# A change to a kernel

A Trainium2 kernel in raw Bass. Each change is traced through the code before it is run; then its result is given, and at the end why.

## The inputs

From the reference program:

~~~python
D_MODEL = 1024
BATCH = 1
SEQ = 512
DEPTH = 1
EPS = 1e-6
NEG_INF = -1e30
FORCE_SCORE = 1e4
N_BRANCH = 3
GMLP_WIDTH = 1024
GMLP_GROUPS = 4
GMLP_GROUP_DIM = GMLP_WIDTH // GMLP_GROUPS
GMLP_CHUNK = 128
NSA_HEADS = 16
NSA_KV_GROUPS = 4
NSA_HEAD_DIM = 64
NSA_HPG = NSA_HEADS // NSA_KV_GROUPS
NSA_Q_WIDTH = NSA_HEADS * NSA_HEAD_DIM
NSA_KV_WIDTH = NSA_KV_GROUPS * NSA_HEAD_DIM
CMP_BLOCK = 32
CMP_STRIDE = 16
CMP_HIDDEN = 256
SEL_BLOCK = 64
SEL_TOP_N = 16
WINDOW = 512
NSA_Q_CHUNK = 64
RNN_WIDTH = 1024
RNN_HEADS = 16
RNN_HEAD_DIM = RNN_WIDTH // RNN_HEADS
CONV_WIDTH = 4
LRU_C = 8.0
D_FF = -(-8 * D_MODEL // (3 * 256)) * 256
IN_SPLITS = (GMLP_WIDTH, GMLP_WIDTH, NSA_Q_WIDTH, 6 * NSA_KV_WIDTH, N_BRANCH * NSA_HEADS, RNN_WIDTH, RNN_WIDTH, N_BRANCH * D_MODEL)
D_IN = sum(IN_SPLITS)
DEPTH_2 = 2
HEAD_DIM = 64
N_HEADS_A = 8
N_HEADS_B = 8
N_KV_HEADS_B = 2
DILATED_BRANCHES = ((128, 1), (512, 4), (2048, 16))
WINDOW_B = 128
REL_BUCKETS = 32
RWKV_HEAD = 64
def setup_inputs(seed=0):
    out = dict(first_inputs(seed))
    for name, value in second_inputs(seed + 1).items():
        if name != "x":
            out[name + "_2"] = value
    return out
def setup_inputs(seed=0):
    import zlib
    import numpy as np
    out = dict(_drawn_inputs(seed))
    spreads = {}
    factors = {'gmlp_ln_b': 2.707,
     'nsa_pe_k': 8.0,
     'rnn_ba': 4.947,
     'rnn_bx': 3.595,
     'attn_sink_2': 8.0,
     'rk_gn_w_2': 2.744,
     'rk_gn_b_2': 6.57,
     'rk_w1_2': 6.127,
     'rk_w2_2': 5.954}
    for name, (base, spread) in spreads.items():
        noise = np.random.default_rng([zlib.crc32(name.encode()), seed]).standard_normal(out[name].shape)
        drawn = base * np.exp(spread * noise) if base else spread * noise
        out[name] = __import__('jax').numpy.asarray(drawn.astype(out[name].dtype))
    for name, factor in factors.items():
        out[name] = (out[name] * factor).astype(out[name].dtype)
    return out
~~~

## The kernel

This version passes the check below. Parts that the changes do not touch are left out, as marked.

~~~python
import math
from contextlib import ExitStack
import numpy as np
import concourse.bass as bass
from concourse import mybir
F32 = mybir.dt.float32
F32R = mybir.dt.float32r
ALU = mybir.AluOpType
ACT = mybir.ActivationFunctionType
AX = mybir.AxisListType
P = 128
S = 512
D = 1024
NB = D // P
QT = S // P
PIECE = 2048
ROOM = 53200
RING = 3
# ... lines 19 to 22 left out
NFF = DFF // P
MLP = 4096
NMLP = MLP // P
NH = 16
NCMP = 31
CH = 64
# ... lines 29 to 47 left out
class Engine:
    def __init__(self, sem):
        self.sem, self.count, self.queue, self.met = sem, 0, [], {}
    def wait(self, *tokens):
        for t in tokens:
            if t is None:
                continue
            if isinstance(t, list):
                self.wait(*t)
            elif self.met.get(id(t[0]), 0) < t[1]:
                self.met[id(t[0])] = t[1]
                self.queue.append(lambda e, t=t: e.wait_ge(t[0], t[1]))
    def do(self, fn, *tokens):
        self.wait(*tokens)
        self.count += 1
        self.queue.append(lambda e: fn(e).then_inc(self.sem, 1))
        return (self.sem, self.count)
    def quiet(self, fn, *tokens):
        self.wait(*tokens)
        self.queue.append(fn)
    def dma(self, out, in_, sem, value, *tokens):
        self.wait(*tokens)
        self.queue.append(lambda e: e.dma_start(out, in_).then_inc(sem, 16))
        return (sem, value)
    def now(self):
        return (self.sem, self.count)
class Core:
    pass
def program(nc, I, out, dbg=None):
    stop = dbg["stop"] if dbg else None
    with ExitStack() as ctx:
        names = iter(range(10 ** 6))
        def semaphore(name):
            return ctx.enter_context(nc.semaphore(f"{name}{next(names)}"))
        psum = [ctx.enter_context(nc.psum_tensor(f"bank{i}", [P, 512], F32)) for i in range(8)]
# ... lines 83 to 85 left out
        def region(level, size, *splits):
# ... lines 87 to 89 left out
            pairs, used = [], sum(lv[2] for lv in levels)
            for n in splits:
                pairs.append([sub.enter_context(nc.sbuf_tensor(f"{part}{next(names)}", [P, n], F32R))
# ... lines 93 to 98 left out
            levels.append((sub, sub.enter_context(nc.sbuf_tensor(f"arena{next(names)}", [P, size], F32)), own + size, size))
            top[0] = 0
            return pairs
        def alloc(n):
            arena, size = levels[-1][1], levels[-1][3]
            a = arena[:, top[0]:top[0] + n]
            top[0] += n
            assert top[0] <= size, (top[0], size)
            return a
        def alloc3(a, b):
            return alloc(a * b).rearrange("p (a b) -> p a b", b=b)
        def barrier():
            tokens = [e.now() for e in (pe, act, dve, pool)]
            for e in (pe, act, dve, pool):
                e.wait(tokens)
# ... lines 114 to 120 left out
        slots = [ring_t[:, i * PIECE:(i + 1) * PIECE] for i in range(RING)]
        slot_sem = [semaphore("w") for _ in range(RING)]
# ... lines 123 to 126 left out
        state = {"issued": 0, "at": 0, "off": 0, "freed": 0,
                 "limit": [name for name, _, _ in pieces].index("w_ro")}
        def issue(token):
# ... lines 130 to 133 left out
            sp.dma(slots[i % RING][:, 0:n], I[name][:, a:a + n], slot_sem[i % RING], 0, token)
            state["issued"] += 1
        def take(name, n):
            i = state["at"]
            assert pieces[i][0] == name and state["off"] + n <= pieces[i][2], (name, pieces[i])
            assert i < state["issued"], "the ring is too small"
            ap = slots[i % RING][:, state["off"]:state["off"] + n]
            token = (slot_sem[i % RING], 16 * (i // RING + 1))
            state["off"] += n
            if state["off"] == pieces[i][2]:
                state["at"] += 1
                state["off"] = 0
            return ap, token
        def release(token):
            while state["freed"] < state["at"] and state["issued"] < state["limit"]:
                issue(token)
                state["freed"] += 1
        def resume():
            state["limit"] = len(pieces) + RING
            release([e.now() for e in (pe, act, dve, pool)])
        for _ in range(RING):
            issue(None)
        bank_free = [None] * 8
        turn = [0]
        def bank():
            i = turn[0] % ROT
            turn[0] += 1
            return i, psum[i], bank_free[i]
        def mm(out_, lhsT, rhs, start, stop_, last, *tokens):
            if last:
                return pe.do(lambda e: e.matmul(out_, lhsT, rhs, start=start, stop=stop_, skip_group_check=True), *tokens)
            return pe.quiet(lambda e: e.matmul(out_, lhsT, rhs, start=start, stop=stop_, skip_group_check=True), *tokens)
        def tr(out_, in_, ident_, last, *tokens):
            if last:
                return pe.do(lambda e: e.transpose(out_, in_, ident_), *tokens)
            return pe.quiet(lambda e: e.transpose(out_, in_, ident_), *tokens)
        def gemm(name, nblocks, kt, rhs, rhs_token, evac):
            for nb in range(nblocks):
                i, ps, free = bank()
                for k in range(kt):
                    w, wt = take(name, P)
                    t = mm(ps[:, :], w, rhs(k), k == 0, k == kt - 1, k == kt - 1, free, wt, rhs_token)
# ... lines 176 to 185 stand in the diff
            j = halves["at"] % 3
# ... lines 187 to 199 stand in the diff
                i, ps, free = bank()
                for k in range(kt):
                    if n % 8 == 0:
                        got, hi, lo, wt, j = halves["ready"].pop(0)
                        assert got == name, (got, name)
                    c = slice((n % 8) * P, (n % 8 + 1) * P)
                    xh, xl = parts(k)
                    mm(ps[:, :], hi[:, c], xh, k == 0, False, False, free, wt, rhs_token(k))
                    mm(ps[:, :], hi[:, c], xl, False, False, False)
                    last = k == kt - 1 or n % 8 == 7 or (each is not None and nb == nblocks - 1)
                    t = mm(ps[:, :], lo[:, c], xh, False, k == kt - 1, last)
                    if each is not None and nb == nblocks - 1:
                        each[k] = t
                    if n % 8 == 7:
                        halves["free"][j] = t
                        if k < kt - 1:
                            split_weights()
                    n += 1
                bank_free[i] = evac(nb, ps, t)
                if n % 8 == 0:
                    split_weights()
        def gemm_tokens_split(name, sets, parts, x_token, evac):
            for n in range(sets):
                banks = [bank() for _ in range(QT)]
                toks = []
                for k in range(NB):
                    if k % 2 == 0:
                        got, hi, lo, wt, j = halves["ready"].pop(0)
                        assert got == name, (got, name)
                    c = slice((k % 2) * 512, (k % 2) * 512 + 512)
                    for qt, (i, ps, free) in enumerate(banks):
                        xh, xl = (p[:, qt * P:(qt + 1) * P] for p in parts(k))
                        mm(ps[:, :], xh, hi[:, c], k == 0, False, False, free, wt, x_token(k))
                        mm(ps[:, :], xh, lo[:, c], False, False, False)
                        t = mm(ps[:, :], xl, hi[:, c], False, k == NB - 1, k == NB - 1 or (k % 2 == 1 and qt == QT - 1))
                        if k == NB - 1:
                            toks.append(t)
                    if k % 2 == 1:
                        halves["free"][j] = t
                        if k < NB - 1:
                            split_weights()
                for qt, (i, ps, free) in enumerate(banks):
                    bank_free[i] = evac(n, qt, ps, toks[qt])
                split_weights()
        vec_t = alloc(NVEC)
        vec, at = {}, 0
        for name, n in VECS:
            vec[name] = vec_t[:, at:at + n]
            at += n
        ident = alloc(P)
        tri = alloc(P)
        ones = alloc(P)
        bd = alloc(P)
        bdm = alloc(P)
        eps = alloc(4)
        c_tok = load([(vec_t, I["vecs"][:, :]), (ident, I["ident"][:, :]), (tri, I["tri"][:, :]), (bd, I["bd"][:, :])])
        k1 = pool.do(lambda e: e.memset(ones, 1.0 / D))
        k2 = pool.do(lambda e: e.memset(eps[:, 0:1], EPS))
        k2 = pool.do(lambda e: e.memset(eps[:, 1:2], GN_EPS))
        k3 = dve.do(lambda e: e.tensor_scalar(bdm, bd, 1.0 / CH, None, ALU.mult), c_tok)
        xT = alloc3(NB, S)
        x_tok = load([(xT, I["xT"].rearrange("(k p) t -> p k t", p=P))])
# ... lines 262 to 280 stand in the diff
                                                                 ALU.mult, ALU.mult), tok)
            return t
        def normed_split(src, gain, raw, parts, r, tok):
            out_ = []
# ... lines 285 to 304 stand in the diff
            return eng.do(lambda e: e.tensor_copy(dst, src), *tokens)
        def turns(nb):
            return act if nb % 2 else dve
        def stopped(name, ap):
            if stop == name:
                barrier()
                shape = dbg["out"]
                s = semaphore("dbg")
                sp.dma(shape, ap, s, 16, [e.now() for e in (pe, act, dve, pool)])
                sp.wait((s, 16))
                return True
            return False
        def emit():
            with nc.Block() as block:
                for e, reg in ((sp, block.sync), (pool, block.gpsimd), (act, block.scalar),
                               (pe, block.tensor), (dve, block.vector)):
# ... lines 321 to 324 left out
        T = Core()
        T.pe = pe
        T.act = act
        T.dve = dve
        T.pool = pool
        T.sp = sp
        T.vec = vec
        T.I = I
        T.alloc = alloc
        T.alloc3 = alloc3
        T.bank = bank
        T.mm = mm
        T.tr = tr
        T.gemm = gemm
        T.take = take
        T.release = release
        T.resume = resume
        T.ring_t = ring_t
        T.copy = copy
        T.psum = psum
        T.bank_free = bank_free
        T.xT = xT
        T.ident = ident
        T.top = top
        T.rstd_of = rstd_of
        T.normed = normed
        T.add_normed = add_normed
        T.load = load
        T.barrier = barrier
        T.stopped = stopped
        T.state = state
        T.eps = eps
        T.tri = tri
        T.turns = turns
        T.base = 0
        T.region = region
        T.splitting = splitting
        T.gemm_split = gemm_split
        T.split = split
# ... lines 364 to 369 stand in the diff
        T.ones = ones
        layer1(T)
        if state.get("stopped"):
            emit()
            return
        attention2(T)
# ... lines 376 to 382 left out
        t = [pe.now(), act.now(), dve.now(), pool.now()]
        s = semaphore("out")
        sp.dma(out.rearrange("(k p) t -> p k t", p=P), xT, s, 16, t)
        sp.wait((s, 16))
        assert state["at"] == len(pieces)
        emit()
def both(*parts):
    parts = list(parts)
    while parts:
        for q in list(parts):
            if next(q, parts) is parts:
                parts.remove(q)
def layer1(g):
    pe, act, dve, pool, vec, I = g.pe, g.act, g.dve, g.pool, g.vec, g.I
    alloc, alloc3, bank, mm, tr, gemm, take, release = g.alloc, g.alloc3, g.bank, g.mm, g.tr, g.gemm, g.take, g.release
    copy, psum, bank_free, xT, ident, top = g.copy, g.psum, g.bank_free, g.xT, g.ident, g.top
    hs, = g.region(1, 3 * NB * S, NB * S)
    yA, yB, yC = alloc3(NB, S), alloc3(NB, S), alloc3(NB, S)
    def part(parts, k):
# ... lines 402 to 415 stand in the diff
                    (wsT, I["wsT"].rearrange("p (a b) -> p a b", b=P)), (bsB, I["bs"][0, :].partition_broadcast(P).rearrange("p (a b) -> p a b", b=P))])
    w_tok = pool.do(lambda e: e.affine_select(out=wsT, in_=wsT, compare_op=ALU.is_ge, fill=0.0, base=0,
# ... lines 418 to 427 stand in the diff
        b = act.do(lambda e: e.activation(st[:, qt, 2:3], st[:, qt, 1:2], ACT.Sqrt, scale=1.0 / D, bias=g.eps[:, 0:1]), b)
        b = dve.do(lambda e: e.reciprocal(st[:, qt, 3:4], st[:, qt, 2:3]), b)
        b = dve.do(lambda e: e.scalar_tensor_tensor(V[:, qt, :], V[:, qt, :], st[:, qt, 3:4], lng, ALU.mult, ALU.mult), b, l_tok)
        return dve.do(lambda e: e.tensor_tensor(V[:, qt, :], V[:, qt, :], lnb, ALU.add), b)
    ln_tok = [ln(qt) for qt in range(QT)]
    uT = alloc3(NB, S)
    g.gemm_split("w_u", NB, NB, lambda k: part(hs, k), lambda k: None,
         lambda nb, ps, t: act.do(lambda e: e.activation(uT[:, nb, :], ps[:, :], ACT.Gelu_apprx_tanh), t))
    u_tok = act.now()
    for fb in range(NB):
        i, ps, free = bank()
# ... lines 439 to 441 left out
        a = dve.do(lambda e, fb=fb, ps=ps: e.tensor_tensor(
            yA[:, fb, :].rearrange("p (n t) -> p n t", t=P), ps[:, :].rearrange("p (n t) -> p n t", t=P),
            bsB[:, fb // 2, :].unsqueeze(1).broadcast_to((P, QT, P)), ALU.add), t, u_tok)
        bank_free[i] = a
        dve.do(lambda e, fb=fb: e.tensor_tensor(yA[:, fb, :], yA[:, fb, :], uT[:, fb, :], ALU.mult), a)
# ... lines 447 to 452 left out
    ks, kw = (alloc(8 * S).rearrange("p (h g s) -> p h g s", h=2, g=4) for _ in range(2))
# ... lines 454 to 459 left out
    slots, gws = g.region(3, None, 3 * 1024, NB * 48)
    gw, gT = yB[:, 0, 0:NB * 48], yB[:, 1, :]
    gw_tok = g.load([(gw, I["w_gate"][:, :])])
    g.splitting(slots, "w_q", "w_kv", "w_vt")
# ... lines 464 to 466 left out
    def kv_evac(nb, ps, t):
        eng = act if nb % 2 else dve
        what, half = nb // 2, nb % 2
        for gi in range(2):
            grp = 2 * half + gi
            src = ps[64 * gi:64 * gi + 64, :]
            if what < 2:
                dst = (kc2, vc2)[what]
                t2 = copy(eng, dst[0:64, grp, :], src, t)
                t2 = copy(eng, dst[64:128, grp, 0:S - 1], src[:, 1:S], t)
            else:
                dst = (ks, kw)[what - 2]
# ... lines 479 to 485 left out
    i, ps, free = bank()
# ... lines 487 to 492 left out
    bank_free[i] = t = copy(dve, gT[0:48, :], ps[0:48, :], t)
    i, ps, free = bank()
    for qt in range(QT):
        t = tr(ps[:, qt * 48:qt * 48 + 48], gT[0:48, qt * P:(qt + 1) * P], ident[0:48, 0:48], qt == QT - 1, free, t)
    bank_free[i] = act.do(lambda e, ps=ps: e.activation(gat, ps[:, 0:192].rearrange("p (a b) -> p a b", b=48), ACT.Sigmoid), t)
# ... lines 498 to 506 left out
    for kind in range(2):
        src = (kc2, vc2)[kind]
        for hb in range(2):
# ... lines 510 to 520 left out
            bank_free[i] = act.do(lambda e, ps=ps, c=c: e.activation(hid[:, c, 0:124], ps[:, 0:124], ACT.Gelu_apprx_tanh,
                                                                     bias=peb[:, c:c + 1]), a)
    h2 = act.now()
    i, ps, free = bank()
# ... lines 525 to 527 left out
    bank_free[i] = copy(dve, kc[64:128, :], ps[0:64, 0:124], t)
    i, ps, free = bank()
# ... lines 530 to 533 left out
    bank_free[i] = kc_tok = copy(dve, vcS[0:NCMP, :, :], ps[0:NCMP, 0:256].rearrange("p (a b) -> p a b", b=64), t)
# ... lines 535 to 541 left out
    for qt in range(QT):
# ... lines 543 to 569 left out
    def scores(h, br, buf):
        K = (ks, kw)[br][:, h % 2, h // 4, :]
        tiles = []
        for qt in range(QT):
# ... lines 574 to 578 left out
        for qt, n, i, ps, t, m in tiles:
            dve.do(lambda e, ps=ps, qt=qt: e.tensor_tensor(ps[:, qt * P:(qt + 1) * P], ps[:, qt * P:(qt + 1) * P],
                                                           g.tri, ALU.add), t)
            dve.wait(dve.now(), Pb_free[buf])
            maxima.append(dve.do(lambda e, ps=ps, n=n, m=m: e.tensor_reduce(m[:, 0:1], ps[:, 0:n], AX.X, ALU.max, negate=True)))
        done = []
        for (qt, n, i, ps, t, m), a in zip(tiles, maxima):
# ... lines 586 to 594 left out
        for qt in range(QT):
# ... lines 596 to 617 left out
        i, ps, free = bank()
        for qt in range(QT):
# ... lines 620 to 622 left out
        bank_free[i] = c = copy(dve, PT[j][0:NCMP, :], ps[0:NCMP, :], t, PT_free[j])
# ... lines 624 to 626 left out
    ready = {0: weights(*jobs[0], 0, exps[0])}
    o_free = [None, None]
    for n, (h, br) in enumerate(jobs):
# ... lines 630 to 637 left out
        last = values(h, br, n % 3, ready[n], o)
# ... lines 639 to 644 left out
    slots, = g.region(2, None, 3 * 1024)
# ... lines 646 to 658 left out
    for dst, name in ((bda, "rnn_wa"), (bdx, "rnn_wx")):
# ... lines 660 to 694 left out
    for nb in range(NB):
        for w, dst, bias in ((bda, rr, "rnn_ba"), (bdx, ii, "rnn_bx")):
# ... lines 697 to 702 left out
    def decays(blocks):
        for nb in blocks:
# ... lines 705 to 707 left out
            sq = a2[nb % 2]
# ... lines 709 to 711 left out
    def scans():
        for nb in range(NB):
            b = act.do(lambda e, nb=nb: e.activation(ii[:, nb, :], ii[:, nb, :], ACT.Sqrt, scale=-1.0), tk[nb])
            a = dve.do(lambda e, nb=nb: e.tensor_tensor(xc[:, nb, :], xc[:, nb, :], ii[:, nb, :], ALU.mult), b)
            scan_tok[nb] = dve.do(lambda e, nb=nb: e.tensor_tensor_scan(ii[:, nb, :], rr[:, nb, :], xc[:, nb, :], 0.0, ALU.mult, ALU.add), a)
# ... lines 717 to 731 left out
    slots, ys = g.region(2, None, 3 * 1024, NB * S)
    x_tok = g.load([(xT, I["xT"].rearrange("(k p) t -> p k t", p=P))])
    mg = alloc3(NB, S)
    r = alloc(S)
    gt = [alloc(S) for _ in range(2)]
    gt_free = [None, None]
    tt = alloc(S)
    g.splitting(slots, "w_mb0", "w_mb1", "w_mb2", "w_o")
    def split_all(src, parts, *tokens):
        return [g.split(src[:, k, :], *(p[:, k * S:(k + 1) * S] for p in parts), *tokens) for k in range(NB)]
    y_tok = split_all(yA, ys)
    m_tok = [None] * NB
    for c in range(3):
# ... lines 745 to 749 left out
        def add(n, ps, t):
            q = gt[n % 2]
            if c == 0:
                m_tok[n] = a = gt_free[n % 2] = dve.do(lambda e: e.tensor_tensor(mg[:, n, :], ps[:, :], q, ALU.mult), t, got["s"])
                return a
            b = gt_free[n % 2] = dve.do(lambda e: e.tensor_tensor(tt, ps[:, :], q, ALU.mult), t, got["s"], dve.now())
            m_tok[n] = dve.do(lambda e: e.tensor_tensor(mg[:, n, :], mg[:, n, :], tt, ALU.add), b, m_tok[n])
            return b
        used = [None] * NB
        for nb in range(NB):
            g.gemm_split(f"w_mb{c}", 1, NB, lambda k: part(hs, k), lambda k: None, lambda _, ps, t: gate(nb, ps, t))
            g.gemm_split(f"w_mb{c}", 1, NB, lambda k: part(ys, k), lambda k: y_tok[k], lambda _, ps, t: add(nb, ps, t),
                         used if nb == NB - 1 else None)
        src = (yB, yC, mg)[c]
# ... lines 764 to 773 stand in the diff
        return
    g.barrier()
    half = NFF // 2
    slots, hs, prs = g.region(1, None, 3 * 1024, NB * S, half * S)
    fo = alloc3(NB, S)
    r = alloc(S)
# ... lines 780 to 787 stand in the diff
        free = pe.now()
        first = []
        def gate(n, ps, t):
            nb = n // 2
            q, x = sg[nb % 2], px[nb % 2]
            if n % 2 == 0:
                a = act.do(lambda e: e.activation(q, ps[:, :], ACT.Silu), t, used[nb % 2])
                first[:] = [a]
                return a
            a = dve.do(lambda e: e.tensor_tensor(x, ps[:, :], q, ALU.mult), t, first)
            pr_tok[nb] = used[nb % 2] = g.split(x, *(p[:, nb * S:(nb + 1) * S] for p in prs), a, free)
# ... lines 799 to 806 stand in the diff
        return
    g.barrier()
def mlp(g, layer):
    act, dve, pe = g.act, g.dve, g.pe
    half = NMLP // 2
    slots, hs, hids = g.region(1, None, 3 * 1024, NB * S, half * S)
    fo = g.alloc3(NB, S)
    r = g.alloc(S)
# ... lines 815 to 822 stand in the diff
        hid_tok = [None] * half
        free = pe.now()
        def evac(nb, ps, t):
            q, x = relu[nb % 2], square[nb % 2]
            a = act.do(lambda e: e.activation(q, ps[:, :], ACT.Relu), t, used[nb % 2])
            b = dve.do(lambda e: e.tensor_tensor(x, q, q, ALU.mult), a)
            hid_tok[nb] = used[nb % 2] = g.split(x, *(p[:, nb * S:(nb + 1) * S] for p in hids), b, free)
# ... lines 830 to 837 stand in the diff
    alloc, alloc3, bank, mm, tr, gemm, take, release = g.alloc, g.alloc3, g.bank, g.mm, g.tr, g.gemm, g.take, g.release
    copy, psum, bank_free, xT, ident, top = g.copy, g.psum, g.bank_free, g.xT, g.ident, g.top
    g.region(1, 2 * NB * S + 12 * S + QT * S + QT * P + 8)
    oT = alloc3(NB, S)
    qT = alloc3(NB, S)
    kT = alloc(8 * S).rearrange("p (h g s) -> p h g s", h=2, g=4)
    kb = alloc(4 * S).rearrange("p (h g s) -> p h g s", h=2, g=2)
    for q in (kT, kb):
        pool.do(lambda e, q=q: e.memset(q[0:64, 1], 0.0))
        pool.do(lambda e, q=q: e.memset(q[64:128, 0], 0.0))
# ... lines 848 to 850 left out
    slots, hs = g.region(2, None, 3 * 1024, NB * S)
# ... lines 852 to 857 left out
    for half in range(2):
        i, ps, free = bank()
        t = mm(ps[0:16, :], tab[0:32, :], oh[0:32, half * 512:half * 512 + 512], True, True, True, free, ld)
        bank_free[i] = b_tok = copy(dve, bv[0:16, half * 512:half * 512 + 512], ps[0:16, :], t)
# ... lines 862 to 864 left out
    t = g.rstd_of(xT, r)
    g.splitting(slots, "w_a2")
    h_tok = g.normed_split(xT, vec["norm_g"][:, 0:8], hT, hs, r, t)
    def evac(nb, ps, t):
        eng = act if nb % 2 else dve
        if nb < 8:
            return (act.do(lambda e: e.activation(qT[:, nb, :], ps[:, :], ACT.Copy, scale=0.125), t) if nb % 2 else
                    dve.do(lambda e: e.tensor_scalar(qT[:, nb, :], ps[:, :], 0.125, None, ALU.mult), t))
        if nb < 12:
            copy(eng, kT[0:64, 0, nb - 8, :], ps[0:64, :], t)
            return copy(eng, kT[64:128, 1, nb - 8, :], ps[64:128, :], t)
        for gi in range(2):
            for c in range(2):
                t2 = copy(eng, kb[64 * c:64 * c + 64, c, gi, :], ps[64 * gi:64 * gi + 64, :], t)
        return t2
    g.gemm_split("w_a2", 13, NB, lambda k: [p[:, k * S:(k + 1) * S] for p in hs], lambda k: h_tok[k], evac)
    vbw = [take("w_vb", P) for _ in range(NB)]
    i, ps, free = bank()
    for qt in range(QT):
# ... lines 884 to 887 left out
    bank_free[i] = copy(dve, VB, ps[:, :].rearrange("p (a b) -> p a b", b=P), t)
    ws = [take("w_va", 512) for _ in range(NB)]
    for qt in range(QT):
        i, ps, free = bank()
        for k in range(NB):
            t = mm(ps[:, :], hT[:, k, qt * P:(qt + 1) * P], ws[k][0], k == 0, k == NB - 1, k == NB - 1, free, ws[k][1])
        bank_free[i] = copy(g.turns(qt), VA[:, qt, :], ps[:, :], t)
# ... lines 895 to 899 left out
    bt_sem = [g.semaphore("bt") for _ in range(3)]
# ... lines 901 to 910 left out
    def bias(h):
        b = BT[h % 3]
        sc = I["scratch"]
        src = bass.AP(tensor=sc.tensor, offset=sc.offset + h * 1024, ap=[[1, P], [1, 896]])
        pool.dma(b, src, bt_sem[h % 3], 0, BT_free[h % 3], bv_tok)
        return pool.do(lambda e: e.tensor_tensor(b, b, mA if h < 8 else mB, ALU.add), (bt_sem[h % 3], 16 * (h // 3 + 1)), mk)
# ... lines 917 to 921 left out
        for qt in range(QT):
# ... lines 923 to 935 left out
        for qt, pb in tiles:
# ... lines 937 to 940 left out
    def weights(h, buf, b):
# ... lines 942 to 946 left out
        for qt in range(QT):
            pb = Pb[buf][:, qt, slice(*keys(h, qt))]
            out.append(dve.do(lambda e, pb=pb, qt=qt: e.tensor_scalar(pb, pb, m[:, 4, qt:qt + 1], None, ALU.mult), a))
        return out
    def values(h, buf, tok, o, free_o):
        b0 = 64 * (h % 2)
        tiles = []
        def take_tile(kt, j, a0, a1, c):
            V = VA[:, kt, h * 64:h * 64 + 64] if h < 8 else VB[:, kt, (h - 8) // 4 * 64:(h - 8) // 4 * 64 + 64]
            PT_free[j] = last[0] = mm(o[b0:b0 + 64, a0:a1], V, PT[j][:, a0:a1], kt == 0, kt == QT - 1, True, c,
                                      free_o if kt == 0 else None)
        for kt in range(QT):
            qs = [qt for qt in range(QT) if keys(h, qt)[0] <= kt * P < keys(h, qt)[1]]
            a0, a1 = qs[0] * P, (qs[-1] + 1) * P
            i, ps, free = bank()
            for qt in qs:
                t = tr(ps[:, qt * P:(qt + 1) * P], Pb[buf][:, qt, kt * P:(kt + 1) * P], ident, qt == qs[-1], free, tok)
            j = n_pt[0] % NPT
            n_pt[0] += 1
            bank_free[i] = c = copy(act, PT[j][:, a0:a1], ps[:, a0:a1], t, PT_free[j])
            tiles.append((kt, j, a0, a1, c))
            if kt == QT - 1:
                Pb_free[buf] = t
# ... lines 970 to 973 left out
    exps, last = {}, [None]
    for h in range(2):
        both(scores(h, h % 3))
    ready = {0: weights(0, 0, exps[0])}
    bias_tok.append(bias(2))
    o_free = [None, None]
    for h in range(NH):
        if h + 1 < NH:
            ready[h + 1] = weights(h + 1, (h + 1) % 3, exps[h + 1])
        if h + 3 < NH:
            bias_tok.append(bias(h + 3))
        o = psum[6 + (h // 2) % 2]
        both(scores(h + 2, (h + 2) % 3) if h + 2 < NH else iter(()),
             values(h, h % 3, ready[h], o, o_free[(h // 2) % 2] if h % 2 == 0 else None))
        if h % 2 == 1:
            o_free[(h // 2) % 2] = o_tok = copy(act, oT[:, h // 2, :], o[:, :], last[0])
    if g.stopped("oT", oT):
        g.state["stopped"] = True
        return
# ... lines 993 to 1003 stand in the diff
        return
    g.barrier()
    mlp(g, 0)
    if g.stopped("x4", xT):
        g.state["stopped"] = True
        return
    g.barrier()
def rwkv(g):
    g.region(1, 3 * NB * S + 6 * S)
    pe, act, dve, pool, vec, I = g.pe, g.act, g.dve, g.pool, g.vec, g.I
    alloc, alloc3, bank, mm, tr, gemm = g.alloc, g.alloc3, g.bank, g.mm, g.tr, g.gemm
    copy, psum, bank_free, xT, ident, top = g.copy, g.psum, g.bank_free, g.xT, g.ident, g.top
# ... lines 1016 to 1019 left out
        pool.do(lambda e, q=q: e.memset(q[0:64, 1, :], 0.0))
        pool.do(lambda e, q=q: e.memset(q[64:128, 0, :], 0.0))
    x_sem = g.semaphore("kept")
    x_tok = pool.dma(I["kept_x"].rearrange("(k p) t -> p k t", p=P), xT, x_sem, 16)
    slots, mix = g.region(2, None, 3 * 1024, NB * S)
    hT = alloc3(NB, S + 2)
    r, own = alloc(S), alloc(48)
    raw = [alloc(S) for _ in range(2)]
    raw_free = [None, None]
    mp, mn = vec["mu_prev"], vec["mu_next"]
    g.splitting(slots, "w_rw", "w_ra", "w_rg1", "w_rr", "w_rk", "w_rv")
    z_tok = pool.do(lambda e: e.memset(hT[:, :, 0:1], 0.0), pool.now())
    z_tok = pool.do(lambda e: e.memset(hT[:, :, S + 1:S + 2], 0.0), z_tok)
    a = dve.do(lambda e: e.tensor_tensor(own, mp, mn, ALU.add))
    own_tok = dve.do(lambda e: e.tensor_scalar(own, own, -1.0, 1.0, ALU.mult, ALU.add), a)
    t = g.rstd_of(xT, r)
    h_tok = g.normed(xT, vec["norm_g"][:, 32:40], hT[:, :, 1:S + 1], r, t)
    used = [None] * NB
    def mixed(c):
        out = []
        for k in range(NB):
            m, q = 8 * c + k, raw[k % 2]
            a = act.do(lambda e, k=k, m=m, q=q: e.activation(q, hT[:, k, 1:S + 1], ACT.Copy, scale=own[:, m:m + 1]),
                       h_tok, z_tok, own_tok, raw_free[k % 2])
            a = dve.do(lambda e, k=k, m=m, q=q: e.scalar_tensor_tensor(q, hT[:, k, 0:S], mp[:, m:m + 1], q, ALU.mult, ALU.add), a)
            a = dve.do(lambda e, k=k, m=m, q=q: e.scalar_tensor_tensor(q, hT[:, k, 2:S + 2], mn[:, m:m + 1], q, ALU.mult, ALU.add), a)
            raw_free[k % 2] = t = g.split(q, *(p[:, k * S:(k + 1) * S] for p in mix), a, used[k])
            out.append(t)
        return out
    def halves(dst, ps, f, t):
        act.do(lambda e: e.activation(dst[0:64, 0, :], ps[0:64, :], f), t)
        return act.do(lambda e: e.activation(dst[64:128, 1, :], ps[64:128, :], f), t)
    for c, name, nblocks, evac in (
# ... lines 1053 to 1059 left out
        used = [None] * NB
# ... lines 1061 to 1089 left out
    for q in (pe, act, dve, pool):
        q.wait(x_tok)
    for q in [Sb, LT, MK, g.ring_t]:
        pool.do(lambda e, q=q: e.memset(q, 0.0))
    for b in sets:
        pool.do(lambda e, b=b: e.memset(b.SAV[0:64], 0.0))
    dve.do(lambda e: e.tensor_scalar(omka, vec_k, -1.0, 1.0, ALU.mult, ALU.add))
    w2_sem = [g.semaphore("w2") for _ in range(3)]
    g.barrier()
    for e in (pe, act, dve, pool):
        e.wait(ld)
    engines = (pe, act, dve, pool)
# ... lines 1102 to 1106 left out
        i, ps, free = bank()
        t = mm(ps[:, :], g.bd, t1, True, True, True, free, s)
        bank_free[i] = s = act.do(lambda e, ps=ps: e.activation(t2, ps[:, :], ACT.Sqrt), t)
# ... lines 1110 to 1117 left out
    def begin(*stages):
        for e in engines:
            e.wait(*(done.get(q) for q in stages))
# ... lines 1121 to 1125 left out
    def head(n):
# ... lines 1127 to 1136 left out
        i, ps, free = bank()
        t = mm(ps[:, :], w2[:, 0, :], tw[:, d, :], True, True, True, free, w2_tok)
        bank_free[i] = s1 = act.do(lambda e, ps=ps: e.activation(sg, ps[:, :], ACT.Sigmoid, bias=vec["w0"][:, 8 * d + b:8 * d + b + 1]), t)
        i, ps, free = bank()
        t = mm(ps[:, :], w2[:, 1, :], ta[:, d, :], True, True, True, free)
        bank_free[i] = s2 = act.do(lambda e, ps=ps: e.activation(aa, ps[:, :], ACT.Sigmoid, bias=vec["a0"][:, 8 * d + b:8 * d + b + 1]), t)
        yield
        st = -1 if d else 1
        a = dve.do(lambda e: e.tensor_tensor_scan(cs[:, ::st], rm, sg[:, ::st], 0.0, ALU.mult, ALU.add), s1)
        last = chunks(cs)[:, :, 0:1] if d else chunks(cs)[:, :, CH - 1:CH]
# ... lines 1147 to 1156 left out
        for hh in range(2):
            half = slice(64 * hh, 64 * hh + 64)
# ... lines 1159 to 1164 left out
        for hh in range(2):
            half = slice(64 * hh, 64 * hh + 64)
# ... lines 1167 to 1175 left out
        i, ps, free = bank()
        t = mm(ps[:, :], g.bd, t2, True, True, True, free, c)
        bank_free[i] = dve.do(lambda e, ps=ps: e.tensor_tensor(bons[n % 4], vT[:, b, :], ps[:, :], ALU.mult), t)
        end(("head", n))
    def middle(n):
# ... lines 1181 to 1184 left out
        for q in range(4):
# ... lines 1186 to 1192 left out
            for hh in range(2):
                half = slice(64 * hh, 64 * hh + 64)
# ... lines 1195 to 1256 left out
        for q in range(2):
# ... lines 1258 to 1263 left out
            for hh in range(2):
                half = slice(64 * hh, 64 * hh + 64)
# ... lines 1266 to 1315 left out
    def tail(n):
        b, d = n // 2, n % 2
        O, w2 = psum[6 + n % 2], w2_of(b)
        begin(("advance", n), ("tail", n - 1), ("head", n))
        a = copy(dve, oS, O[:, :])
        t = mm(O[:, :], g.bdm, oS, True, True, True, a)
        yield
        a = dve.do(lambda e: e.tensor_tensor(oS, oS, O[:, :], ALU.subtract), t)
        s = act.do(lambda e: e.activation(q1, oS, ACT.Square), a)
# ... lines 1325 to 1327 left out
        s = act.do(lambda e: e.activation(q2, O[:, :], ACT.Sqrt, bias=g.eps[:, 1:2]), t)
        yield
        for q in range(4):
            cols = slice(q * P, (q + 1) * P)
            r = dve.do(lambda e, cols=cols: e.reciprocal(q2[:, cols], q2[:, cols]), s)
            yield
        a = dve.do(lambda e: e.tensor_tensor(oS, oS, q2, ALU.mult), r)
        a = dve.do(lambda e: e.tensor_scalar(oS, oS, vec["gn_w"][:, b:b + 1], vec["gn_b"][:, b:b + 1], ALU.mult, ALU.add), a)
        t = mm(O[:, :], w2[:, 2 + d, :], tg[:, d, :], True, True, True, s)
        yield
        a = pool.do(lambda e: e.tensor_tensor(oS, oS, bons[n % 4], ALU.add), a)
# ... lines 1339 to 1341 left out
        else:
            a = dve.do(lambda e: e.tensor_tensor(oS, oS, O[:, :], ALU.mult), a, t)
            pool.do(lambda e: e.tensor_tensor(rT[:, b, :], ysum, oS, ALU.add), a)
        end(("tail", n))
    stages = ((advance, 0, 24), (tail, -1, 20), (head, 2, 14), (middle, 1, 36))
    for n in range(-2, 17):
# ... lines 1348 to 1353 left out
        for q in running:
            for _ in q[0]:
                pass
    yT = rT
    g.barrier()
    g.resume()
    g.barrier()
    if g.stopped("y6", yT):
        g.state["stopped"] = True
        return
# ... lines 1364 to 1375 stand in the diff
        return
    g.barrier()
    mlp(g, 1)
def _fm(w):
    k, n = w.shape
    return np.ascontiguousarray(w.reshape(k // P, P, n // P, P).transpose(1, 2, 0, 3).reshape(P, -1))
def _tm(w):
# ... lines 1383 to 1387 left out
    nb, me = 16, 8
# ... lines 1389 to 1391 left out
def _constants():
# ... lines 1393 to 1397 left out
    c["bd"] = np.kron(np.eye(2), np.ones((64, 64))).astype(f)
# ... lines 1399 to 1418 left out
def _layout(x):
    a = {n: np.asarray(v) for n, v in x.items()}
    o = _constants()
    o["xT"] = np.ascontiguousarray(a["x"][0].T)
# ... lines 1423 to 1434 left out
    for c in range(3):
        parts = [_fm(mg[:, c * D:(c + 1) * D]).reshape(P, NB, 1024), _fm(br[c]).reshape(P, NB, 1024)]
# ... lines 1437 to 1448 left out
    for layer in range(2):
        for j in range(2):
            half = slice(j * MLP // 2, (j + 1) * MLP // 2)
# ... lines 1452 to 1466 left out
    src = {"g_pre_mix": "g_pre_mix", "g_post_mix": "g_post_mix", "g_pre_ffn": "g_pre_ffn", "g_post_ffn": "g_post_ffn",
# ... lines 1468 to 1473 left out
def kernel(**inputs):
# ... lines 1475 to 1478 left out
    I = {n: nc.dram_tensor(f"in_{n}", a.shape, mybir.dt.from_np(a.dtype), kind="ExternalInput").ap()
         for n, a in arrays.items()}
    I["kept_x"] = nc.dram_tensor("kept_x", (D, S), F32, kind="Internal").ap()
    I["scratch"] = nc.dram_tensor("scratch", (16, 1024), F32, kind="Internal").ap()
# ... lines 1483 to 1486 left out
~~~

## The check

Each version is built for the chip and then run in the instruction-level simulator with its race detector on. The run must end, and the outputs must be finite and agree with the reference within bounds. A version can fail by a data race, a semaphore race, a deadlock, NaN or inf, wrong values, a read of memory that it has not written, or a refusal by the build. The simulator fills memory that was never written with NaN and refuses most reads of bytes that still belong to an earlier tile.

## Change 1, to the kernel above

~~~diff
--- before.py
+++ after.py
@@ -176,10 +176,10 @@
                 release(t)
                 bank_free[i] = evac(nb, ps, t)
         halves = {"names": (), "ready": [], "at": 0, "slots": None, "free": [None] * 3}
-        def split(src, hi, lo, *tokens):
+        def split(src, hi, lo, *tokens, low=dve):
             a = act.do(lambda e: e.activation(hi, src, ACT.Copy), *tokens)
-            return [a, dve.do(lambda e: e.tensor_tensor(lo, src, hi.bitcast(F32), ALU.subtract), a)]
-        def split_weights():
+            return [a, low.do(lambda e: e.tensor_tensor(lo, src, hi.bitcast(F32), ALU.subtract), a)]
+        def split_weights(low=dve):
             i = state["at"]
             if i >= len(pieces) or pieces[i][0] not in halves["names"]:
                 return
@@ -187,13 +187,14 @@
             halves["at"] += 1
             raw, wt = take(pieces[i][0], 1024)
             hi, lo = (q[:, j * 1024:(j + 1) * 1024] for q in halves["slots"])
-            t = split(raw, hi, lo, wt, halves["free"][j])
+            t = split(raw, hi, lo, wt, halves["free"][j], low=low)
             release(t)
             halves["ready"].append((pieces[i][0], hi, lo, t, j))
         def splitting(slots, *names_):
             halves.update(names=names_, slots=slots, free=[None] * 3)
+            pool.wait(pool.now())
             for _ in range(3):
-                split_weights()
+                split_weights(pool)
         def gemm_split(name, nblocks, kt, parts, rhs_token, evac, each=None):
             n = 0
             for nb in range(nblocks):
@@ -262,19 +263,31 @@
         region(1, None)
         for e in (pe, act, dve, pool):
             e.wait(c_tok, k1, k2, k3, x_tok)
+        class Squares:
+            def __init__(self):
+                self.buf, self.used, self.n, self.last = [alloc(S) for _ in range(2)], [None, None], 0, None
+            def add(self, block, *tokens):
+                q = self.buf[self.n % 2]
+                t = act.do(lambda e: e.activation(q, block, ACT.Square), self.used[self.n % 2], *tokens)
+                self.product()
+                self.last = (q, self.n, t)
+                self.n += 1
+            def product(self):
+                if self.last:
+                    q, n, t = self.last
+                    self.used[n % 2] = self.token = mm(psum[6][:, :], ones, q, n == 0, n == NB - 1, True, bank_free[6], t)
+            def rstd(self, dst):
+                assert self.n == NB
+                self.product()
+                bank_free[6] = a = act.do(lambda e: e.activation(dst, psum[6][:, :], ACT.Sqrt, bias=eps[:, 0:1]), self.token)
+                return dve.do(lambda e: e.reciprocal(dst, dst), a)
         def rstd_of(src, dst, *tokens):
             mark = top[0]
-            sq = [alloc(S) for _ in range(2)]
-            used = [None, None]
-            i, ps, free = bank()
+            sums = Squares()
             for k in range(NB):
-                q = sq[k % 2]
-                t = act.do(lambda e, q=q, k=k: e.activation(q, src[:, k, :], ACT.Square), used[k % 2], *tokens)
-                used[k % 2] = m = mm(ps[:, :], ones, q, k == 0, k == NB - 1, True, free, t)
-            a = act.do(lambda e: e.activation(dst, ps[:, :], ACT.Sqrt, bias=eps[:, 0:1]), m)
-            bank_free[i] = a
+                sums.add(src[:, k, :], *tokens)
             top[0] = mark
-            return dve.do(lambda e: e.reciprocal(dst, dst), a)
+            return sums.rstd(dst)
         def normed(src, gain, dst, r, tok):
             for k in range(NB):
                 t = dve.do(lambda e, k=k: e.scalar_tensor_tensor(dst[:, k, :], src[:, k, :], gain[:, k:k + 1], r,
@@ -285,20 +298,28 @@
             for k in range(NB):
                 t = dve.do(lambda e, k=k: e.scalar_tensor_tensor(raw[:, k, :], src[:, k, :], gain[:, k:k + 1], r,
                                                                  ALU.mult, ALU.mult), tok)
-                out_.append(split(raw[:, k, :], *(p[:, k * S:(k + 1) * S] for p in parts), t))
+                out_.append(split(raw[:, k, :], *(p[:, k * S:(k + 1) * S] for p in parts), t, low=pool if k % 2 else dve))
             return out_
-        def gather(fo, j):
+        def squared(dst, sums):
+            def evac(nb, ps, t):
+                a = copy(turns(nb), dst[:, nb, :], ps[:, :], t)
+                sums.add(dst[:, nb, :], a)
+                return a
+            return evac
+        def gather(fo, j, sums):
             def evac(nb, ps, t):
                 if j == 0:
                     return copy(turns(nb), fo[:, nb, :], ps[:, :], t, act.now(), dve.now())
-                return dve.do(lambda e: e.tensor_tensor(fo[:, nb, :], fo[:, nb, :], ps[:, :], ALU.add), t, act.now())
+                a = dve.do(lambda e: e.tensor_tensor(fo[:, nb, :], fo[:, nb, :], ps[:, :], ALU.add), t, act.now())
+                sums.add(fo[:, nb, :], a)
+                return a
             return evac
         def add_normed(src, gain, r, tok):
             for k in range(NB):
                 t = dve.do(lambda e, k=k: e.scalar_tensor_tensor(src[:, k, :], src[:, k, :], gain[:, k:k + 1], r,
                                                                  ALU.mult, ALU.mult), tok)
-                t = pool.do(lambda e, k=k: e.tensor_tensor(xT[:, k, :], xT[:, k, :], src[:, k, :], ALU.add), t)
-            return t
+                adder = dve if k % 3 == 1 or k == NB - 1 else pool
+                adder.do(lambda e, k=k: e.tensor_tensor(xT[:, k, :], xT[:, k, :], src[:, k, :], ALU.add), t)
         def copy(eng, dst, src, *tokens):
             if eng is act:
                 return act.do(lambda e: e.activation(dst, src, ACT.Copy), *tokens)
@@ -364,6 +385,8 @@
         T.gemm_tokens_split = gemm_tokens_split
         T.normed_split = normed_split
         T.gather = gather
+        T.squared = squared
+        T.Squares = Squares
         T.semaphore = semaphore
         T.bd = bd
         T.bdm = bdm
@@ -402,14 +425,14 @@
         return [p[:, k * S:(k + 1) * S] for p in parts]
     slots, = g.region(2, None, 3 * 1024)
     r = alloc(S)
+    t = g.rstd_of(xT, r)
     g.splitting(slots, "w_v", "w_u")
-    t = g.rstd_of(xT, r)
     h_tok = g.normed_split(xT, vec["g_pre_mix"], yB, hs, r, t)
     V = alloc3(QT, D)
     lng, lnb = alloc(D), alloc(D)
     wsT = alloc3(4, P)
     bsB = alloc3(4, P)
-    sums = alloc(QT * 2)
+    row_sums = alloc(QT * 2)
     st = alloc(QT * 4).rearrange("p (a b) -> p a b", b=4)
     sqs = yA[:, 0:2, :].rearrange("p a b -> p (a b)")
     l_tok = g.load([(lng, I["ln_g"][0, :].partition_broadcast(P)), (lnb, I["ln_b"][0, :].partition_broadcast(P)),
@@ -418,10 +441,10 @@
                                               pattern=[[0, 4], [1, P]], channel_multiplier=-1), l_tok)
     g.gemm_tokens_split("w_v", 2, lambda k: part(hs, k), lambda k: h_tok[k], lambda half, qt, ps, t: act.do(
         lambda e: e.activation(V[:, qt, half * 512:half * 512 + 512], ps[:, :], ACT.Gelu_apprx_tanh,
-                               accum_out=sums[:, 2 * qt + half:2 * qt + half + 1]), t))
+                               accum_out=row_sums[:, 2 * qt + half:2 * qt + half + 1]), t))
     v_tok = act.now()
     def ln(qt):
-        a = dve.do(lambda e: e.tensor_tensor(st[:, qt, 0:1], sums[:, 2 * qt:2 * qt + 1], sums[:, 2 * qt + 1:2 * qt + 2], ALU.add), v_tok)
+        a = dve.do(lambda e: e.tensor_tensor(st[:, qt, 0:1], row_sums[:, 2 * qt:2 * qt + 1], row_sums[:, 2 * qt + 1:2 * qt + 2], ALU.add), v_tok)
         a = dve.do(lambda e: e.tensor_scalar(st[:, qt, 0:1], st[:, qt, 0:1], 1.0 / D, None, ALU.mult), a)
         a = dve.do(lambda e: e.tensor_scalar(V[:, qt, :], V[:, qt, :], st[:, qt, 0:1], None, ALU.subtract), a)
         b = act.do(lambda e: e.activation(sqs, V[:, qt, :], ACT.Square, accum_out=st[:, qt, 1:2]), a)
@@ -764,10 +787,13 @@
         y_tok = [g.split(src[:, k, :], *part(ys, k), used[k], m_tok[k] if c == 2 else None) for k in range(NB)]
     mo = yA
     top[0] = NB * S + S
+    act.wait(dve.now())
+    sums = g.Squares()
     g.gemm_split("w_o", NB, NB, lambda k: part(ys, k), lambda k: y_tok[k],
-                 lambda nb, ps, t: copy(g.turns(nb), mo[:, nb, :], ps[:, :], t))
+                 g.squared(mo, sums))
     pool.wait(x_tok)
-    t = g.rstd_of(mo, r, act.now(), dve.now())
+    dve.wait(x_tok)
+    t = sums.rstd(r)
     x_tok = g.add_normed(mo, vec["g_post_mix"], r, t)
     if g.stopped("x1", xT):
         g.state["stopped"] = True
@@ -780,8 +806,9 @@
     sg = [alloc(S) for _ in range(2)]
     px = [alloc(S) for _ in range(2)]
     used = [None, None]
+    sums = g.Squares()
+    t = g.rstd_of(xT, r)
     g.splitting(slots, "w_fi0", "w_fo0", "w_fi1", "w_fo1")
-    t = g.rstd_of(xT, r)
     h_tok = g.normed_split(xT, vec["g_pre_ffn"], fo, hs, r, t)
     for j in range(2):
         pr_tok = [None] * half
@@ -799,8 +826,8 @@
             return a
         g.gemm_split(f"w_fi{j}", 2 * half, NB, lambda k: [p[:, k * S:(k + 1) * S] for p in hs], lambda k: h_tok[k], gate)
         g.gemm_split(f"w_fo{j}", NB, half, lambda k: [p[:, k * S:(k + 1) * S] for p in prs], lambda k: pr_tok[k],
-                     g.gather(fo, j))
-    t = g.rstd_of(fo, r, act.now(), dve.now())
+                     g.gather(fo, j, sums))
+    t = sums.rstd(r)
     g.add_normed(fo, vec["g_post_ffn"], r, t)
     if g.stopped("x2", xT):
         g.state["stopped"] = True
@@ -815,8 +842,9 @@
     relu = [g.alloc(S) for _ in range(2)]
     square = [g.alloc(S) for _ in range(2)]
     used = [None, None]
+    sums = g.Squares()
+    t = g.rstd_of(g.xT, r)
     g.splitting(slots, *(f"w_m{a}{layer}{b}" for a in (1, 2) for b in range(2)))
-    t = g.rstd_of(g.xT, r)
     gain = g.vec["norm_g"]
     h_tok = g.normed_split(g.xT, gain[:, 32 * layer + 16:32 * layer + 24], fo, hs, r, t)
     for j in range(2):
@@ -830,8 +858,8 @@
             return a
         g.gemm_split(f"w_m1{layer}{j}", half, NB, lambda k: [p[:, k * S:(k + 1) * S] for p in hs], lambda k: h_tok[k], evac)
         g.gemm_split(f"w_m2{layer}{j}", NB, half, lambda k: [p[:, k * S:(k + 1) * S] for p in hids],
-                     lambda k: hid_tok[k], g.gather(fo, j))
-    t = g.rstd_of(fo, r, act.now(), dve.now())
+                     lambda k: hid_tok[k], g.gather(fo, j, sums))
+    t = sums.rstd(r)
     g.add_normed(fo, gain[:, 32 * layer + 24:32 * layer + 32], r, t)
 def attention2(g):
     pe, act, dve, pool, vec, I = g.pe, g.act, g.dve, g.pool, g.vec, g.I
@@ -993,11 +1021,12 @@
     g.barrier()
     slots, os_ = g.region(2, None, 3 * 1024, NB * S)
     u, r = alloc3(NB, S), alloc(S)
+    sums = g.Squares()
     g.splitting(slots, "w_ao")
     o_tok = [g.split(oT[:, k, :], *(p[:, k * S:(k + 1) * S] for p in os_)) for k in range(NB)]
     g.gemm_split("w_ao", NB, NB, lambda k: [p[:, k * S:(k + 1) * S] for p in os_], lambda k: o_tok[k],
-                 lambda nb, ps, t: copy(g.turns(nb), u[:, nb, :], ps[:, :], t))
-    t = g.rstd_of(u, r, act.now(), dve.now())
+                 g.squared(u, sums))
+    t = sums.rstd(r)
     g.add_normed(u, vec["norm_g"][:, 8:16], r, t)
     if g.stopped("x3", xT):
         g.state["stopped"] = True
@@ -1364,12 +1393,14 @@
     slots, ys = g.region(2, None, 3 * 1024, NB * S)
     x_tok = g.load([(xT, I["kept_x"].rearrange("(k p) t -> p k t", p=P))])
     u, r = kT, alloc(S)
+    sums = g.Squares()
     g.splitting(slots, "w_ro")
     y_tok = [g.split(yT[:, k, :], *(p[:, k * S:(k + 1) * S] for p in ys)) for k in range(NB)]
     g.gemm_split("w_ro", NB, NB, lambda k: [p[:, k * S:(k + 1) * S] for p in ys], lambda k: y_tok[k],
-                 lambda nb, ps, t: copy(g.turns(nb), u[:, nb, :], ps[:, :], t))
-    t = g.rstd_of(u, r, act.now(), dve.now())
+                 g.squared(u, sums))
+    t = sums.rstd(r)
     pool.wait(x_tok)
+    dve.wait(x_tok)
     g.add_normed(u, vec["norm_g"][:, 40:48], r, t)
     if g.stopped("x5", xT):
         g.state["stopped"] = True
~~~

### Trace

**Step 1. The hunks in order.**
- `split`, `split_weights`: a `low` engine for the `lo` half; default still `dve`.
- `splitting`: `pool.wait(pool.now())`, then three splits with `lo` written by `pool`.
- `Squares`, `rstd_of`: two `S` buffers; sums go into `psum[6]` guarded by `bank_free[6]`, instead of a rotated bank.
- `normed_split`: odd `k` has `lo` on `pool`.
- `squared`, `gather`: evacuations also square each block.
- `add_normed`: `xT` adds at k=1,4,7 on `dve`, the rest on `pool`; it returns nothing.
- `T.squared`, `T.Squares` exported.
- `layer1`: `rstd_of` before `splitting`; `sums` becomes `row_sums`; `w_o` uses `Squares`, with `act.wait(dve.now())` and `dve.wait(x_tok)`.
- FFN, `mlp`, `w_ao`, `w_ro`: `Squares` replaces the closing `rstd_of`.

**Step 2. `split` with `low=pool`.** Does the Pool read `src` or write `lo` too early? Act waits `wt` and `halves["free"][j]`, writes `hi`, and returns `a`; `low.do(..., a)` waits on it. The weight DMA and the slot's last matmul are therefore behind `a`. The returned list holds both tokens, so `release(t)` makes SP wait for Act and Pool before refilling the ring slot. All operands are in SBUF. The Trainium skill's PSUM page bars GpSimd from PSUM, and no PSUM operand is given to it here. `lo` has the same dtype as before.

**Step 3. `splitting`.** `free` becomes `[None] * 3`, so the first three `lo` writes have only `a` and the Pool's own wait. Printed reuses of space, such as FFN, `w_ao` and the rwkv output, stand behind `g.barrier()`, which makes all four engines wait for all four. Some region changes sit beside left-out lines, so their barriers cannot be read. Moving `rstd_of` ahead takes no weight piece, so `take` order is unchanged.

**Step 4. `Squares.add` by hand.** Trip n=0: square into buf 0, no product, `last=(buf0,0,t0)`. n=1: square into buf 1; `product()` issues n=0 with start true, waiting `bank_free[6]` and t0; `used[0]` is set. n=2: square into buf 0 waits `used[0]`; product 1 follows. n=7: square into buf 1 waits product 5, issued at n=6; product 6 is issued. `rstd` issues product 7 with stop true, and Sqrt waits `self.token`. Eight products, one start, one stop. Each buffer is rewritten only after its product. The lambdas capture per-call `q` and `block`, so late binding does no harm.

**Step 5. Can bank 6 be handed out meanwhile?** `ROT` is left out. The passing code uses `o = psum[6 + (h // 2) % 2]` as an accumulator while `scores` and `values` rotate through `bank()`, and rwkv uses `psum[6 + n % 2]` likewise. A rotation including 6 would damage those accumulators, so 6 lies outside it. `first_mm` clears one bank only, so a group open in bank 6 does not disturb the gemm groups in other banks.

**Step 6. Bank 6 between tenants.** In `attention2`, `o_free` starts as None. Could head 0 write while the Sqrt of `rstd_of` reads? Sqrt → reciprocal → `normed_split` → `h_tok` → PE in `w_a2`, well before. After the heads, `g.barrier()` precedes `w_ao`. In rwkv, barriers stand on both sides. At `w_o` the first product waits t0, an Act token queued after `act.wait(dve.now())`; earlier Act and DVE reads of bank 6 are behind it.

**Step 7. Deadlock in the interleave?** In a gemm the PE queue gets block n, then product n-1, which waits square n-1. That square waits its evacuation and product n-3, both emitted earlier. In `gather` with j=1, the DVE add for block n waits `act.now()`, including square n-1, which waits DVE add n-1. Every wait names an instruction emitted before it, and `take` still asserts `i < state["issued"]`. No cycle can form.

**Step 8. `normed_split` on the Pool.** `fo` is `raw` in `mlp` and FFN, and `gather` at j=0 waits `t`, `act.now()`, `dve.now()`, with no Pool token. Could a copy overwrite `fo[:, 1, :]` while the Pool reads it? `t` is a PE token of the second gemm. PE first waited `h_tok[k]` for every k in the first gemm, and `h_tok[1]` contains the Pool token. That orders it. In `layer1`, `gT` overwrites `yB[:, 1, :]` after matmuls behind the same tokens; the `gw` load covers only block 0, which is even and stays on `dve`.

**Step 9. The reads replaced.** The old `rstd_of(fo, r, act.now(), dve.now())` made Act wait for evacuations. Now each Square waits its own block's `a`. `add_normed` scales Act-written odd blocks on DVE: it waits the reciprocal, which waited Sqrt, later on Act's strict FIFO than the copies and Squares. The in-place scaling cannot overtake a Square.

**Step 10. `w_o` buffers.** `top[0] = NB * S + S` places the two squares exactly over `gt[0]` and `gt[1]`. The last readers are DVE multiplies in `add`; `act.wait(dve.now())` closes it, and those multiplies had waited Act's gate writes.

**Step 11. `add_normed` on two engines.** Blocks are disjoint in `xT`. DVE now needs the reloaded `xT`: `dve.wait(x_tok)` is present at `w_o` and at `w_ro`. At `w_ao`, FFN and `mlp` no reload occurs. Readers of the new `xT` come after `g.barrier()`, or after the final `t`, which lists both `dve.now()` and `pool.now()`. The `kept_x` store follows a barrier too. The now-None `x_tok` has no later printed use.

**Step 12. Names and space.** `row_sums` replaces every printed use of the old tensor, avoiding a rebind by `sums = g.Squares()` before the lambdas run. In `mlp` the split pairs take 2·(3072+4096+8192)=30720 words and the arena 4096+512+1024+1024+1024+1024 (temporary)=8704, or 39424 of 53200. `xT` and the ring add 10240; ident, tri, ones, bd and bdm add 640, and eps 4. That gives 50308, leaving 2892 words for `NVEC`, whose count is left out. The printed vector names suggest hundreds, though the exact total cannot be formed.

**Step 13. Weighing.** No printed access is left unordered. The riskiest is the Pool's read of `fo` against the next `gather`, closed by PE's wait on `h_tok[k]`; bank 6 is next, closed by its place outside the rotation. The remaining doubt is in hidden region code and the level-0 size. The forecast is a pass.

Verdict before the run: it passes the check (chance of passing: 86 in 100).

### Result

The version failed with a data race.

~~~text
RaceCondition: Single-core race (core 0)
WRITE(arena5) without proper synchronization with prior op READ(arena5) which is Pool instruction #33, but this WRITE is only synchronized with Pool instructions through #32. The current op is SDMA packets on HWDGE queue of SP (qSPDynamicHW) engines 0,1,2,3,4,5,6,7,8,9,10,11,12,13,14,15 (#12 on engine 0).
Prior Instruction I-659 :  PL TensorTensor wait:S[act1]>=60 out=[dt.float32r@lo21_set:[[3072, 128], [1, 1024]]] in=[dt.float32@arena5_set:[[11244, 128], [1, 1024]], dt.float32@hi20_set:[[3072, 128], [1, 1024]]] op=AluOpType.subtract  update:S[pool3]++1
Current Instruction I-84 :  SP DMACopy wait:S[dve2]>=69 out=[dt.float32@arena5_set:[[11244, 128], [1, 2048]]] in=[dt.float32@in_w_kv_set:[[8192, 128], [1, 2048]]] queue=qSPDynamicHW mode=Copy oob_is_err=True cce_op=AluOpType.bypass single_packet=False ant_dge_precooked=True  update:S[w6]+=16
~~~

## Trying a fix

Pool #33 reads a ring slot into `lo21_set`; SP's `w_kv` DMA overwrites that 2048-word slot waiting on `dve2` >= 69, with Pool known only through #32. `split_weights` takes 1024 words, so `release(t)` issues nothing after a piece's first half and drops its tokens. The three startup splits on `pool`, #31 to #33, cover the first `w_q` piece and half the second. The fourth, on `dve`, completes the second and issues the fifth piece, the first of `w_kv`, into its slot. Its list omits #33. The change's `split_weights(pool)` broke the rule that one DVE token covered both halves. SP needs both halves' tokens. Holding the previous split's tokens mends every splitting phase, including `w_mb`, `w_ao` and `w_ro`, and keeps the Pool work.

~~~diff
--- before.py
+++ after.py
@@ -176,5 +176,5 @@
                 release(t)
                 bank_free[i] = evac(nb, ps, t)
-        halves = {"names": (), "ready": [], "at": 0, "slots": None, "free": [None] * 3}
+        halves = {"names": (), "ready": [], "at": 0, "slots": None, "free": [None] * 3, "held": None}
         def split(src, hi, lo, *tokens, low=dve):
             a = act.do(lambda e: e.activation(hi, src, ACT.Copy), *tokens)
@@ -189,5 +189,6 @@
             hi, lo = (q[:, j * 1024:(j + 1) * 1024] for q in halves["slots"])
             t = split(raw, hi, lo, wt, halves["free"][j], low=low)
-            release(t)
+            release([t, halves["held"]])
+            halves["held"] = t
             halves["ready"].append((pieces[i][0], hi, lo, t, j))
         def splitting(slots, *names_):
~~~

A 2048-word piece holds at most two 1024-word splits, so the current and previous token lists cover every reader. The fourth split's release now waits for Pool #33. The held token is always emitted earlier, `wait` accepts nested lists and None, and no memory or instruction count changes, so no new cycle is expected. The remaining risk is a second race hidden by this one, in later regions whose setup is left out. A pass is likely. Chance of passing: 82 in 100.

The patched version passed the check.

The run confirms the cure inside the simulator; the patched version was not run on a chip. Each refill of a two-split piece now waits the tokens of both splits, and the Pool subtracts stay. The refill only gives up its overlap with a Pool read still under way. The message itself gives Pool #33 as the reader, Pool #32 as the last one known, and a `w_kv` DMA as the writer. That #31 to #33 are the three startup splits, and that `w_kv` is the fifth piece, rests partly on left-out lines, so these two are likely rather than recounted. The try's "no memory or instruction count changes" holds for memory and for the counts kept by `do`, but the patch can add `wait_ge` calls to SP's queue. `w_mb`, `w_ao` and `w_ro` were not tested alone.

## Why change 1 failed

The deciding rule, that a refill must wait every reader of the piece, comes from the code. Before the change both subtracts ran on DVE, so the later count covered the earlier one; Act's `hi` copies are still covered that way. A chip would be exposed too: the Trainium skill's architecture page says engines run in parallel and meet only through semaphores.

The trace in hindsight. Step 2 is false: "The returned list holds both tokens, so `release(t)` makes SP wait for Act and Pool before refilling the ring slot." That holds for one split's tokens, but the trace assumed one split per piece. `PIECE = 2048`, `take(..., 1024)` and the `release` loop on `state["freed"] < state["at"]` show two. Running four splits by hand, with `low` pool, pool, pool, dve, would have shown the second piece mixed.

Step 3 noted three Pool splits and stopped before the fourth. Step 13's "No printed access is left unordered" falls with it.

The first `splitting`, for `w_v`, escapes: the matmuls before the fourth split wait `h_tok[1]`, whose Pool subtract is queued after the third split's. Places where neither the right operand nor other work ahead of the fourth split waits for a later Pool token, such as the first `w_mb0` gemm (`lambda k: None`), were exposed in the same way wherever a refill follows; the failing version stopped before it reached that gemm. The patched version covers such places through the same `release` line.

To carry over. When work moves from one engine to another for only some trips, list every reader of each buffer that is released once for several reads. A later token covers earlier readers only while they sit on the same in-order engine, or while the later work itself waits for them through other tokens.
